# A change to a kernel

A Trainium2 kernel in raw Bass. Each change is traced through the code before it is run; then its result is given, and at the end why.

## The inputs

From the reference program:

~~~python
D_MODEL = 1024
BATCH = 1
SEQ = 256
DEPTH = 2
CHUNK = 64
N_META = 16
NORM_EPS = 1e-6
HEAD_DIM = 64
MIX_WIDTH = D_MODEL
ATTN_HEADS = MIX_WIDTH // 2 // HEAD_DIM
KV_HEADS = ATTN_HEADS // 4
Q_PER_KV = ATTN_HEADS // KV_HEADS
ATTN_Q = ATTN_HEADS * HEAD_DIM
ATTN_KV = KV_HEADS * HEAD_DIM
ATTN_COLS = ATTN_Q + 2 * ATTN_KV
WINDOW = 128
WINDOW_CHUNKS = WINDOW // CHUNK
RWKV_HEADS = MIX_WIDTH // 4 // HEAD_DIM
RWKV_W = RWKV_HEADS * HEAD_DIM
W_RANK = 64
A_RANK = 64
G_RANK = 128
RWKV_COLS = 3 * RWKV_W + W_RANK + A_RANK + G_RANK
GN_EPS = 64e-5
CONV_CH = MIX_WIDTH - ATTN_Q - RWKV_W
CONV_K = 31
CONV_COLS = 2 * CONV_CH
IN_COLS = ATTN_COLS + RWKV_COLS + CONV_COLS
PEER_HEADS = 8
N_KEYS = 128
N_EXPERTS = N_KEYS * N_KEYS
PEER_TOPK = 16
PEER_QDIM = 256
PEER_HALF = PEER_QDIM // 2
PEER_BLOCK = 256
kernel_name = "hymba_rwkv7_conformer_swa_peer_trunk"
_drawn_inputs = setup_inputs
def setup_inputs(seed: int = 0) -> dict:
    key = jax.random.key(seed)
    ks = iter(jax.random.split(key, 40))
    nrm = lambda shape, scale: jax.random.normal(next(ks), shape, jnp.float32) * scale
    return {
        "x": nrm((BATCH, SEQ, D_MODEL), 1.0),
        "meta": nrm((N_META, D_MODEL), 1.0),
        "norm1_g": 1.0 + nrm((DEPTH, D_MODEL), 0.02),
        "w_in": nrm((DEPTH, D_MODEL, IN_COLS), D_MODEL ** -0.5),
        "q_norm_g": 1.0 + nrm((DEPTH, HEAD_DIM), 0.02),
        "k_norm_g": 1.0 + nrm((DEPTH, HEAD_DIM), 0.02),
        "attn_sinks": nrm((DEPTH, ATTN_HEADS), 0.5),
        "rwkv_mu": 0.5 + nrm((DEPTH, RWKV_COLS), 0.2),
        "rwkv_w0": -1.0 + nrm((DEPTH, RWKV_W), 0.5),
        "rwkv_w_lora": nrm((DEPTH, W_RANK, RWKV_W), 0.1),
        "rwkv_a0": nrm((DEPTH, RWKV_W), 0.1),
        "rwkv_a_lora": nrm((DEPTH, A_RANK, RWKV_W), 0.5 * A_RANK ** -0.5),
        "rwkv_g_lora": nrm((DEPTH, G_RANK, RWKV_W), G_RANK ** -0.5),
        "rwkv_k_k": 0.85 + nrm((DEPTH, RWKV_W), 0.05),
        "rwkv_k_a": 1.0 + nrm((DEPTH, RWKV_W), 0.05),
        "rwkv_r_k": nrm((DEPTH, RWKV_HEADS, HEAD_DIM), 0.1),
        "rwkv_gn_g": 1.0 + nrm((DEPTH, RWKV_W), 0.02),
        "rwkv_gn_b": nrm((DEPTH, RWKV_W), 0.02),
        "conv_w": nrm((DEPTH, CONV_K, CONV_CH), CONV_K ** -0.5),
        "conv_b": nrm((DEPTH, CONV_CH), 0.02),
        "conv_ln_g": 1.0 + nrm((DEPTH, CONV_CH), 0.02),
        "conv_ln_b": nrm((DEPTH, CONV_CH), 0.02),
        "w_out": nrm((DEPTH, MIX_WIDTH, D_MODEL), 0.5 * MIX_WIDTH ** -0.5),
        "norm2_g": 1.0 + nrm((DEPTH, D_MODEL), 0.02),
        "peer_wq": nrm((DEPTH, D_MODEL, PEER_HEADS * PEER_QDIM), D_MODEL ** -0.5),
        "peer_keys": nrm((DEPTH, PEER_HEADS, 2, N_KEYS, PEER_HALF), PEER_HALF ** -0.5),
        "peer_u": nrm((DEPTH, N_EXPERTS, D_MODEL), D_MODEL ** -0.5),
        "peer_v": nrm((DEPTH, N_EXPERTS, D_MODEL), PEER_HEADS ** -0.5),
    }
def setup_inputs(seed=0):
    import zlib
    import numpy as np
    out = dict(_drawn_inputs(seed))
    spreads = {}
    factors = {'q_norm_g': 3.131,
     'k_norm_g': 3.554,
     'rwkv_k_k': 21.988,
     'rwkv_gn_b': 2.805,
     'conv_ln_b': 2.776,
     'attn_sinks': 64.0}
    for name, (base, spread) in spreads.items():
        noise = np.random.default_rng([zlib.crc32(name.encode()), seed]).standard_normal(out[name].shape)
        drawn = base * np.exp(spread * noise) if base else spread * noise
        out[name] = __import__('jax').numpy.asarray(drawn.astype(out[name].dtype))
    for name, factor in factors.items():
        out[name] = (out[name] * factor).astype(out[name].dtype)
    return out
~~~

## The kernel

This version passes the check below. Parts that the changes do not touch are left out, as marked.

~~~python
from contextlib import ExitStack
import numpy as np
import concourse.bass as bass
from concourse import mybir
ALU = mybir.AluOpType
ACT = mybir.ActivationFunctionType
AX = mybir.AxisListType
F32 = mybir.dt.float32
F32R = mybir.dt.float32r
U32 = mybir.dt.uint32
P = 128
D = 1024
DC = D // P
SEQ = 256
NMETA = 16
T = SEQ + NMETA
DEPTH = 2
HD = 64
NORM_EPS = 1e-6
GN_EPS = 64e-5
CHUNK = 64
ZR, ZCU, ZCG, ZQ, ZK, ZV = 0, 8, 10, 12, 16, 17
NZ = 18
NR = 8
RWKV = (6, 7, 2, 3, 4, 5, 0, 1)
LORA_AT, KK_AT, RK_AT = 5, 8, 13
NOUT = D // P
NCH = -(-T // CHUNK)
PAD = NCH * CHUNK - T
TP = NCH * CHUNK
LEVELS = (1, 2, 4, 8, 16, 32)
CONV_K = 31
CPAD = CONV_K - 1
AH = 8
PH = 8
NKEYS = 128
TOPK = 16
NQ = PH * 2
TILES = ((0, NMETA), (NMETA, P), (NMETA + P, P))
NT = len(TILES)
NEG = -3.0e38
FAR = 1.0e30
VEC = dict(norm1=(0, 8), norm2=(8, 8), qg=(16, 1), kg=(17, 1), mu=(18, 8), w0=(26, 2), a0=(28, 2), k_k=(30, 2),
           k_a=(32, 2), r_k=(34, 2), gn_g=(36, 2), gn_b=(38, 2), conv_b=(40, 2), ln_g=(42, 2), ln_b=(44, 2),
           conv_w=(46, 2 * CONV_K), sink=(46 + 2 * CONV_K, AH))
NVEC = 46 + 2 * CONV_K + AH
RES = dict(ident=(0, P), ones=(P, P), iota=(2 * P, P), norm_eps=(3 * P, 1), gn_eps=(3 * P + 1, 1), fold=(3 * P + 2, 32))
NRES = 3 * P + 34
MIX = {}
NMIX = 0
for _name, _n in (("blk", P), ("mask4", 4 * CHUNK), ("id2", CHUNK), ("negm1", CHUNK), ("negm1T", CHUNK),
                  ("mT", (len(LEVELS) - 1) * CHUNK), ("keep", TP), ("distM", NMETA), ("distA", 144), ("distB", 208)):
    MIX[_name] = (NMIX, _n)
    NMIX += _n
NL = 6
NH = 4
UN = 12
AHEAD = 3
NPROJ = NZ + NOUT + NQ
NU0 = NPROJ
NV0 = NU0 + NKEYS
NW = NV0 + NKEYS
NP = NV0 + AHEAD
NLV = NW - NP
OHT = 4
UB = 4
PEEL = 2 * UB
NEXP = NKEYS * NKEYS
NG = 32
TG = T - NG
REP = P // NG
SLOTS = PH * TOPK // REP
ROWS = 5
TAIL = 2
ARENA = P * (T - NG) + 2 * D
DOT_AT = [3 + 7 * m // 4 for m in range(SLOTS)]
SUM_AT = [64 + 7 * m // 4 for m in range(SLOTS)]
GELU_AT = 60
class Layer:
    def __init__(self, l):
        self.last = l == DEPTH - 1
        self.t0 = NMETA if self.last else 0
        self.nt = T - self.t0
        self.nd = self.nt - NG
        self.steps = self.nd // OHT
        self.split = NKEYS - self.steps
        self.quiet = self.split - 4
        self.tiles = [x for x in TILES if x[0] >= self.t0]
        assert self.split % UB == 0 and self.steps % UB == 0
def times(eng, n0, n1, body):
    whole = (n1 - n0) // UN
    if whole:
        with eng.Fori(0, whole) as it:
            for n in range(n0, n0 + UN):
                body(n, it)
    for n in range(n0 + whole * UN, n1):
        body(n, 0)
LAYERS = [Layer(l) for l in range(DEPTH)]
G0 = [sum(LAYERS[m].steps for m in range(l)) for l in range(DEPTH + 1)]
HM0 = [sum(LAYERS[m].steps - 1 for m in range(l)) for l in range(DEPTH + 1)]
GATE_BANKS = (0, 5)
HALF = D // 2
BLOCKS = ((0, 0), (1, 0), (0, 1), (1, 1))
EQ_BANK, IOTA_BANK = 6, 7
PACK = 4
PACKED = TILES[0]
SCN = [[1 if x == PACKED else 4 for x in L.tiles] for L in LAYERS]
SC0 = [sum(sum(SCN[m]) for m in range(l)) for l in range(DEPTH)]
A0 = [sum(2 * len(LAYERS[m].tiles) for m in range(l)) for l in range(DEPTH + 1)]
KEYS_OF = (NMETA, 144, 208)
V_TILES = (("z", 0, P, (0, 0)), ("z", P, 16, (0, 1)), ("vcat", 0, P, (1, 0)), ("vcat", P, 80, (1, 1)))
Q2_AT = [(1, 0, 0, T), (2, 0, 0, T), (7, 0, 0, T), (0, 0, 0, T), (1, T, 0, 512 - T), (2, T, 512 - T, 2 * T - 512)]
WU, WU_DVE = ((0, 2, 3), (2, 2, 4), (4, 1, 7)), 4
YB = ((0, 4, 6), (4, 1, 4))
HALVES = (slice(0, HD), slice(HD, P))
WARM = dict(first=36, norm=14)
SQ_DVE = 6
PE_STEPS = 7
REQUESTS = 6
SLOPES = [2.0 ** (-8.0 * (h + 1) / AH) for h in range(AH)]
# ... lines 121 to 129 left out
    def put(name, a):
        a = np.asarray(a, np.float32)
        mix[:a.shape[0], MIX[name][0]:MIX[name][0] + MIX[name][1]] = a.reshape(a.shape[0], -1)
# ... lines 133 to 135 left out
    both = lambda a: np.concatenate([a, a], 0)
# ... lines 137 to 144 left out
    def dist(q0, keys):
        q = q0 + np.arange(P)[:, None]
        k = np.asarray(keys)[None]
        qc, kc = (q - NMETA) // CHUNK, (k - NMETA) // CHUNK
        ok = (k < NMETA) | ((kc <= qc) & (kc >= qc - 1))
        return np.where(ok, np.abs(q - k), FAR)
# ... lines 151 to 154 left out
    def __init__(self, eng, sem):
        self.eng, self.sem, self.n = eng, sem, 0
    def __call__(self, ins):
        ins.then_inc(self.sem, 1)
        self.n = self.n + 1
        self.eng.wait_ge(self.sem, self.n)
class Arena:
    def __init__(self, tensor, start=0):
        self.t, self.at = tensor, start
    def take(self, n, parts=P):
        a = self.t[0:parts, self.at:self.at + n]
        self.at += n
        assert self.at <= self.t.shape[1], self.at
        return a
def splits(n):
    return [(a, min(P, n - a)) for a in range(0, n, P)]
def bc(ap, axis, n):
    a = ap.unsqueeze(axis)
    shape = list(a.shape)
    shape[axis] = n
    return a.broadcast_to(shape)
def trunk(nc, h0, vec, res_c, mix_c, lora_c, keys_c, w_c, u_c, v_c, ur_c, out):
    with ExitStack() as ctx:
        def sb(name, cols, dt=F32, parts=P):
            return ctx.enter_context(nc.sbuf_tensor(name, [parts, cols], dt))
        def twice(raw, low, cols):
            with nc.sbuf_tensor(raw, [P, cols], F32) as a:
                pass
            return a, sb(low, cols, F32R)
        def sem(name):
            return ctx.enter_context(nc.semaphore(name))
# ... lines 186 to 195 left out
        zero_t = sb("zeros", P + 2)
        arena_t = sb("arena", ARENA)
        ps = ctx.enter_context(nc.psum_tensor("ps", [P, 8, 512], F32))
# ... lines 199 to 210 left out
        def act_pair(L, i):
            return act_both[:, i % UB, 0:L.nd], act_both[:, i % UB, L.nd:2 * L.nd]
# ... lines 213 to 220 left out
        def res(name):
            a, n = RES[name]
            return res_t[:, a:a + n]
        ident, ones, iota, fold = res("ident"), res("ones"), res("iota"), res("fold")
        def vcol(l, name, i=0, parts=slice(0, P)):
            a = VEC[name][0] + i
            return vecs[parts, l, a:a + 1]
        A = Arena(arena_t)
# ... lines 229 to 236 left out
        def two(n=T):
            return A.take(2 * n).rearrange("p (j t) -> p j t", j=2)
# ... lines 239 to 268 left out
        ti, tt_, xm = (a.rearrange("p j (c t) -> p j c t", c=NCH) for a in (be, ka, t3))
# ... lines 270 to 274 left out
        Z = Arena(z_t)
# ... lines 276 to 285 left out
        C = Arena(pq_t)
# ... lines 287 to 300 left out
        def mix(name, parts=P):
            a, n = MIX[name]
            return mix_m[0:parts, a:a + n]
# ... lines 304 to 310 left out
        s_zero = sem("zeros_set")
# ... lines 312 to 343 left out
        s_ti = sem("inverse_ready")
# ... lines 345 to 347 left out
        s_up = sem("update_in_psum")
# ... lines 349 to 403 left out
        def after(steps):
            next(steps, None)
        def groups(l):
            for i, (s, q) in enumerate((s, q) for s in range(NT) if TILES[s] in LAYERS[l].tiles for q in range(2)):
                yield A0[l] + i, s, q, KEYS_OF[s], kcat if s == 2 else qn[:, 4, :]
        def high_of(l, n):
            at = (l * NW + n) % NH * D
            return whi_t[:, at:at + D]
        def low_of(l, n, t):
            at = (l * NW + n) % NL * D
            return t[:, at:at + D]
# ... lines 415 to 423 left out
            def load(l, n, src, it=0):
                slot = (l * NW + n) % NL
                if l or n >= NL:
                    sp.wait_ge(s_use, l * NW + n - NL + 1 + UN * it)
                sp.dma_start(wraw_t[:, slot * D:(slot + 1) * D], src).then_inc(s_w[slot], 16)
# ... lines 429 to 439 left out
                sp.wait_ge(s_xn, (2 * l + 2) * DC)
                sp.dma_start(keys.rearrange("p m n -> p (m n)"), keys_c[l]).then_inc(s_keys, 16)
                for first, src in ((NU0, u_c), (NV0, v_c)):
                    times(sp, first, first + NKEYS, lambda n, it: load(l, n, src[l, UN * it + n - first], it))
            for b, (tt, hh) in enumerate(BLOCKS):
                sp.wait_ge(s_don[b % 2], b // 2 + 1)
                sp.dma_start(out[tt * P:(tt + 1) * P, hh * HALF:(hh + 1) * HALF],
                             done_t[:, b * HALF:(b + 1) * HALF]).then_inc(s_out, 16)
            sp.wait_ge(s_out, 16 * len(BLOCKS))
        @block.gpsimd
        def _(pool):
            nc.gpsimd.memset(zero_t[:, :], 0.0).then_inc(s_zero, 1)
            g = nc.gpsimd
            link = Link(pool, s_gl)
            def low(l, n, it=0):
                pool.wait_ge(s_hi, l * NW + n + 1 + UN * it)
                g.tensor_tensor(low_of(l, n, wlo_t), low_of(l, n, wraw_t), high_of(l, n).bitcast(F32),
                                ALU.subtract).then_inc(s_lo, 1)
            def lows(l, n0, n1):
                times(pool, n0, n1, lambda n, it: low(l, n, it))
            for l in range(DEPTH):
                lows(l, 0 if l == 0 else AHEAD, NZ + AHEAD)
                pool.wait_ge(s_ea, l * (NZ + NQ) + ZQ)
                link(g.memset(cu[:, :, 0:CPAD], 0.0))
                link(g.tensor_tensor(cu[:, :, CPAD:CPAD + T], z[:, ZCU:ZCU + 2, 1:T + 1], cacc[:, :, :], ALU.mult))
                for k in range(CONV_K):
                    for j in range(2):
                        dst = cacc if k == 0 else ctmp
                        ins = g.tensor_scalar(dst[:, j, :], cu[:, j, k:k + T], vcol(l, "conv_w", j * CONV_K + k),
                                              vcol(l, "conv_b", j) if k == 0 else None, ALU.mult,
                                              *((ALU.add,) if k == 0 else ()))
                        if j == 0:
                            ins.then_inc(s_gl, 1)
                            link.n += 1
                        else:
                            link(ins)
                    if k:
                        ins = g.tensor_tensor(cacc[:, :, :], cacc[:, :, :], ctmp[:, :, :], ALU.add)
                        link(ins) if k < CONV_K - 1 else ins.then_inc(s_conv, 1)
                lows(l, NZ + AHEAD, NP)
                pool.wait_ge(s_ix, l + 1)
                pool.wait_ge(s_use, l * NW + NV0)
                pool.wait_ge(s_gm, G0[l + 1])
                for k in range(2 * SLOTS):
                    n = 2 * SLOTS * l + k
                    if n >= ROWS:
                        pool.wait_ge(s_rf, n - ROWS + 1)
                    g.indirect_dma_start(
                        rows[n % ROWS], None, tables[k // SLOTS],
                        bass.IndirectOffsetOnAxis(g_idx[:, k % SLOTS:k % SLOTS + 1], 0)).then_inc(s_row[n % ROWS], 16)
                if l < DEPTH - 1:
                    for n in range(AHEAD):
                        low(l + 1, n)
        @block.scalar
        def _(act):
            link = Link(act, s_al)
            req = [0]
            done = [0]
            def asked():
                req[0] += 1
                act.wait_ge(s_ar, req[0])
            def root(a, pieces=None, scale=1.0, eps=0.0):
                for dst, src in pieces or ((a, a),):
                    ins = nc.scalar.activation(dst, src, ACT.Sqrt, scale=scale, bias=eps)
                return ins
            def rsqrt(a, pieces=None, scale=1.0, eps=0.0):
                for dst, src in pieces or ((a, a),):
                    ins = nc.scalar.activation(dst, src, ACT.Ln, scale=scale, bias=eps)
                link(ins)
                return nc.scalar.activation(a, a, ACT.Exp, scale=-0.5)
            def norm_scale(l, k):
                act.wait_ge(s_ss, 2 * l + k + 1)
                root(var, ((var, ps[:, 0, 0:T]),), 1.0 / D, res("norm_eps")).then_inc(s_rs, 1)
            def high(l, n, it=0):
                if n >= NW:
                    l, n = l + 1, n - NW
                if l == DEPTH:
                    return
                act.wait_ge(s_w[(l * NW + n) % NL], 16 * (UN // NL) * it + 16 * ((l * NW + n) // NL + 1))
                if l or n >= NH:
                    act.wait_ge(s_use, l * NW + n - NH + 1 + UN * it)
                nc.scalar.copy(high_of(l, n), low_of(l, n, wraw_t)).then_inc(s_hi, 1)
            def x_high(l, k, src, t0=0, chunks=range(DC)):
                for c in chunks:
                    if k != 1:
                        act.wait_ge(s_xn, (2 * l + k // 2) * DC + c + 1)
                    nc.scalar.copy(xh[:, c, t0:T], src[:, c, t0:T]).then_inc(s_xh, 1)
            def square(l, k, c):
                act.wait_ge(s_ed, l * NOUT + c + 1) if k else act.wait_ge(s_hd, DC * (l - 1) + c + 1)
                nc.scalar.activation(sq[:, c, :], h[:, c, :], ACT.Square).then_inc(s_sq, 1)
            def squares(l):
                if l:
                    for c in range(DC):
                        square(l, 0, c)
                else:
                    for half in range(2):
                        w = slice(half * DC // 2, (half + 1) * DC // 2)
                        act.wait_ge(s_h0[half], 16)
                        nc.scalar.activation(sq[:, w, :], h[:, w, :], ACT.Square).then_inc(s_sq, DC // 2)
            def evacuate(l, n, dst, nt):
                high(l, n + AHEAD)
                act.wait_ge(s_use, l * NW + n + 1)
                nc.scalar.copy(dst, ps[:, 1 + n % 2, 0:nt]).then_inc(s_ea, 1)
            def evacuate_stay(l, n):
                c = RWKV[n]
                high(l, n + AHEAD)
                if n == 0:
                    act.wait_ge(s_om, l + 1)
                act.wait_ge(s_use, l * NW + n + 1)
                nc.scalar.activation(zs[:, c, :], ps[:, 1 + n % 2, 0:T], ACT.Identity,
                                     scale=stay[:, c:c + 1]).then_inc(s_ea, 1)
# ... lines 551 to 589 left out
            for l in range(DEPTH):
                L = LAYERS[l]
# ... lines 592 to 606 left out
                for j in range(2):
                    nc.scalar.activation(ea[:, j, :], ps[:, 3 + j, 0:T], ACT.Sigmoid,
                                         bias=vcol(l, "w0", j)).then_inc(s_ag, 1)
                for j in range(2):
                    nc.scalar.activation(aa[:, j, :], ps[:, 5 + j, 0:T], ACT.Sigmoid,
                                         bias=vcol(l, "a0", j)).then_inc(s_ag, 1)
                for j in range(2):
                    nc.scalar.copy(gg[:, j, :], ps[:, 7 if j == 0 else 0, 0:T]).then_inc(s_ag, 1)
                act.wait_ge(s_zs, NR * l + 4)
                for j in range(2):
                    nc.scalar.activation(t2[:, j, :], zs[:, 2 + j, :], ACT.Square,
                                         scale=vcol(l, "k_k", j)).then_inc(s_k2, 1)
                for n in range(LORA_AT, NR):
                    evacuate_stay(l, n)
# ... lines 621 to 647 left out
                for b in range(len(LEVELS) - 1):
                    for j in range(2):
                        act.wait_ge(s_x, 2 * (len(LEVELS) - 1) * l + 2 * b + j + 1)
                        src = ps[:, 3 + j, 0:NCH * CHUNK].rearrange("p (c t) -> p c t", c=NCH)
                        nc.scalar.copy(xm[:, j], src).then_inc(s_xc, 1)
                    for _ in range(5):
                        after(steps)
# ... lines 655 to 703 left out
                def gelu(i, it):
                    high(l, NU0 + i + AHEAD, it)
                    act.wait_ge(s_use, l * NW + NU0 + i + 1 + UN * it)
                    nc.scalar.activation(hid[l][:, bass.ds(UN * it + i, 1), :].squeeze(1),
                                         ps[:, 1 + i % UB, 0:L.nd], ACT.Gelu_apprx_tanh).then_inc(s_gelu, 1)
# ... lines 709 to 724 left out
                def act_high(i, it=0):
                    act.wait_ge(s_use, l * NW + NV0 + i - UB + 1 + UN * it)
                    nc.scalar.copy(act_pair(L, i)[0],
                                   hid[l][:, bass.ds(UN * it + i, 1), :].squeeze(1)).then_inc(s_ah, 1)
                def highs(i, it):
                    high(l, NV0 + i + AHEAD, it)
                    act_high(i + AHEAD, it)
                act.wait_ge(s_gm, G0[l + 1])
                for i in range(AHEAD):
                    act_high(i)
                times(act, 0, GELU_AT, highs)
                act.wait_ge(s_rf, 2 * SLOTS * l + SLOTS)
                nc.scalar.activation(g_dot, g_dot, ACT.Gelu_apprx_tanh).then_inc(s_gg, 1)
                times(act, GELU_AT, NKEYS - AHEAD, highs)
                for i in range(AHEAD):
                    high(l, NW + i)
                if L.last:
                    for b in (0, 2):
                        act.wait_ge(s_ot, b // 2 + 1)
                        nc.scalar.copy(done_t[:, b * HALF:(b + 1) * HALF], ps[:, b, :]).then_inc(s_don[0], 1)
        @block.tensor
        def _(pe):
            def mm(out_, lhsT, rhs, start, stop):
                return nc.tensor.matmul(out_, lhsT, rhs, start=start, stop=stop, skip_group_check=True)
            req = [0]
            def asked():
                req[0] += 1
                pe.wait_ge(s_pe, req[0])
            def warm(n, bank):
                for _ in range(n):
                    mm(ps[:, bank, 0:P], zero_t[:, 0:P], zero_t[:, 0:P], True, True)
            def square_sums(l, k):
                if k:
                    pe.wait_ge(s_qa, (SQ_DVE - 1) * (l + 1))
                for c in (0, *range(SQ_DVE, DC)) if k else range(DC):
                    pe.wait_ge(s_sq, (2 * l + k) * DC + c + 1)
                    last = mm(ps[:, 0, 0:T], ones, sq[:, c, :], c == 0, c == DC - 1)
                last.then_inc(s_ss, 1)
            def tile(l, n, out_of, hi_of, lo_of, it=0, ready=None):
                a, b = whi[:, (l * NW + n) % NH], wlo[:, (l * NW + n) % NL]
                pe.wait_ge(s_lo, l * NP + n + 1 + UN * it)
                for c in range(DC):
                    if ready:
                        ready(c)
                    mm(out_of(c), a[:, c, :], hi_of(c), c == 0, False)
                    mm(out_of(c), a[:, c, :], lo_of(c), False, False)
                    last = mm(out_of(c), b[:, c, :], hi_of(c), False, c == DC - 1)
                last.then_inc(s_use, 1)
            def project(l, n, t0=0, it=0, bank=None, nt=None, ready=None):
                t1_ = T if nt is None else t0 + nt
                o = ps[:, 1 + n % 2 if bank is None else bank, 0:t1_ - t0]
                tile(l, n, lambda c: o, lambda c: xh[:, c, t0:t1_], lambda c: xl[:, c, t0:t1_], it, ready)
            def attention(l):
                pe.wait_ge(s_q2, l + 1)
                pe.wait_ge(s_ea, l * (NZ + NQ) + NZ)
                for c, (bank, at, t0, n) in enumerate(Q2_AT):
                    last = mm(ps[:, bank, at:at + n], blk, sq[:, min(c, 4), t0:t0 + n], True, True)
                last.then_inc(s_q2s, 1)
                yield
# ... lines 784 to 792 left out
                def scores(n, s, q, nk, kt):
                    r = slice(q * HD, (q + 1) * HD)
                    q0, nq = TILES[s]
                    for c in range(4):
                        last = mm(ps[0:nq, 1 + c // 2, (c % 2) * nk:(c % 2 + 1) * nk], qn[r, c, q0:q0 + nq],
                                  kt[r, 0:nk], True, True)
                    last.then_inc(s_ts, 1)
# ... lines 800 to 827 left out
            def x_split(l, k):
                return lambda c: pe.wait_ge(s_xl, (3 * l + k) * DC + c + 1)
            for l in range(DEPTH):
# ... lines 831 to 836 left out
                L = LAYERS[l]
                def proj_in(n):
                    if n >= 2:
                        pe.wait_ge(s_ea, l * (NZ + NQ) + n - 1)
                        if n < NR + 2:
                            pe.wait_ge(s_zs, NR * l + n - 1)
                    project(l, n, ready=None if n else x_split(l, 0))
                for n in range(NZ):
                    if n == LORA_AT:
# ... lines 846 to 848 left out
                        for j in range(2):
                            mm(ps[:, 3 + j, 0:T], lora[0:HD, 0, j * P:(j + 1) * P], th[0:HD, :],
                               True, True).then_inc(s_lora, 1)
                        for j in range(2):
                            mm(ps[:, 5 + j, 0:T], lora[HD:P, 0, j * P:(j + 1) * P], zs[HD:P, 6, :],
                               True, True).then_inc(s_lora, 1)
                        for j in range(2):
                            mm(ps[:, 7 if j == 0 else 0, 0:T], lora[:, 1, j * P:(j + 1) * P], sg[:, :],
                               True, True).then_inc(s_lora, 1)
                    if n == KK_AT:
                        pe.wait_ge(s_ag, 6 * l + 6)
# ... lines 860 to 884 left out
                for c in range(NCH):
# ... lines 886 to 888 left out
                    for j in range(2):
                        for m, a in enumerate((ka, be)):
                            for r in HALVES:
                                mm(ps[r, 5 + c % 2, (j * 4 + 2 * m) * CHUNK:(j * 4 + 2 * m + 2) * CHUNK],
                                   a[r, j, w], alrh[r, :, j, w], True, True)
                        for r in HALVES:
                            last = mm(ps[r, 3 + j, c * CHUNK:(c + 1) * CHUNK], al[r, j, w], be[r, j, w], True, True)
                    last.then_inc(s_gram, 1)
                    if c >= 3:
                        after(steps)
                def product(bank, a, b_, j):
                    for c in range(NCH):
                        for r in HALVES:
                            last = mm(ps[r, bank, c * CHUNK:(c + 1) * CHUNK], a[r, j, c, :], b_[r, j, c, :], True, True)
                    return last
                def quads(out_, a, b_, start=False):
                    for j in range(2):
                        for r in HALVES:
                            last = mm(out_(r, j), a(r, j), b_(r, j), start and j == 0, True)
                    return last
                part = lambda bank, c: lambda r, j: ps[r, bank, (2 * c + j) * HD:(2 * c + j + 1) * HD]
                pe.wait_ge(s_qs, l + 1)
                pe.wait_ge(s_grc, NCH * (l + 1))
                for c in range(NCH):
                    last = quads(part(0 if c < 4 else 7, c % 4), lambda r, j: gram[r, c, j, 0, :],
                                 lambda r, j: vtok[r, c, j, :], c % 4 == 0)
                last.then_inc(s_x0, 1)
                nlev = len(LEVELS) - 1
                for b in range(nlev):
                    for j in range(2):
                        pe.wait_ge(s_ti, 2 * nlev * l + 2 * b + j + 1)
                        product(3 + j, cm, ti, j).then_inc(s_x, 1)
                    after(steps)
                    for j in range(2):
                        pe.wait_ge(s_xc, 2 * nlev * l + 2 * b + j + 1)
                        pe.wait_ge(s_tt, 2 * (nlev + 1) * l + 2 * b + j + 1)
                        if b < nlev - 1:
                            product(5 + j, tt_, xm, j).then_inc(s_up, 1)
                        after(steps)
                        if b == 0:
                            pe.wait_ge(s_x0c, 2 * (l + 1))
                        product(7 - 7 * j, xm, tt_, j).then_inc(s_up, 1)
                        after(steps)
                for c in range(NCH - 1):
                    quads(part(5, c), lambda r, j: ktok[r, c, j, :], lambda r, j: vtok[r, c, j, :], c == 0)
                for k, (c0, cn, bank) in enumerate(WU):
                    for j in range(2):
                        pe.wait_ge(s_tt, 2 * (nlev + 1) * l + 2 * nlev + j + 1)
                        for c in range(c0, c0 + cn):
                            for r in HALVES:
                                at = (2 * (c - c0) + j) * P
                                last = mm(ps[r, bank, at:at + P].rearrange("p (m n) -> p m n", m=2), tt_[r, j, c, :],
                                          vkb[r, c, 3:5, j, :], True, True)
                    last.then_inc(s_wu, 1)
                for c in range(NCH - 1):
                    quads(part(6, c), lambda r, j: vtok[r, c, j, :], lambda r, j: gram[r, c, j, 1, :], c == 0)
                after(steps)
                def solved(c):
                    for k, (c0, cn, bank) in enumerate(WU):
                        if c0 == c:
                            if bank == WU_DVE:
                                pe.wait_ge(s_wud, l + 1)
                            else:
                                pe.wait_ge(s_wua, (len(WU) - 1) * l + len([x for x in WU[:k + 1] if x[2] != WU_DVE]))
# ... lines 953 to 1006 left out
                for m in range(NOUT):
# ... lines 1008 to 1010 left out
                    else:
                        pe.wait_ge(s_ea, l * (NZ + NQ) + NZ)
                    project(l, n, L.t0, ready=None if m else x_split(l, 1))
                square_sums(l, 1)
                warm(WARM["norm"], 3)
                for m in range(NQ):
                    n = NZ + NOUT + m
                    if m >= 2:
                        pe.wait_ge(s_ea, l * (NZ + NQ) + NZ + m - 1)
                    project(l, n, L.t0, ready=None if m else x_split(l, 2))
                pe.wait_ge(s_xd, l + 1)
# ... lines 1022 to 1025 left out
                pe.wait_ge(s_keys, 16 * (l + 1))
                pe.wait_ge(s_ea, (l + 1) * (NZ + NQ))
                for s, (t0, nt) in enumerate(L.tiles):
                    for g in range(SCN[l][s]):
# ... lines 1030 to 1041 left out
                def hidden(i, it=0):
                    if i >= UB and i - UB <= L.split:
                        pe.wait_ge(s_gelu, l * NKEYS + i - UB + 1 + UN * it)
                    elif i >= UB:
                        pe.wait_ge(s_hm, HM0[l] + i - UB - L.split + UN * it)
                    project(l, NU0 + i, L.t0, it, 1 + i % UB, L.nd)
                def spread(k, it=0):
                    pe.wait_ge(s_oh, G0[l] + k + 1 + UN * it)
                    if k >= 2:
                        pe.wait_ge(s_gm, G0[l] + k - 1 + UN * it)
                    for t in range(OHT):
                        last = mm(ps[:, GATE_BANKS[k % 2], t * P:(t + 1) * P], ohB[:, k % 2, t, :],
                                  ohA[:, k % 2, t, :], True, True)
                    last.then_inc(s_gp, 1)
# ... lines 1056 to 1079 left out
                def hidden_spread(k, it):
                    hidden(L.split + k, it)
                    spread(k, it)
                times(pe, PEEL, L.steps, hidden_spread)
                def output_ready(i, it=0):
                    pe.wait_ge(s_act, l * NKEYS + i + 1 + UN * it)
                    n = NV0 + i
                    if n < NP:
                        pe.wait_ge(s_lo, l * NP + n + 1)
                    else:
                        pe.wait_ge(s_lv, l * NLV + n - NP + 1 + UN * it)
                def chunk(i, c):
                    g = l * NW + NV0 + i
                    mm(ps[:, c, 0:2 * L.nd], whi[:, g % NH, c, :], act_both[:, i % UB, 0:2 * L.nd], i == 0, True)
                    return mm(ps[:, c, 0:L.nd], wlo[:, g % NL, c, :], act_pair(L, i)[0], False, True)
                def output(i, it=0):
                    output_ready(i, it)
                    for c in range(DC):
                        last = chunk(i, c)
                    last.then_inc(s_use, 1)
# ... lines 1100 to 1123 left out
        def _(dve):
# ... lines 1125 to 1127 left out
            def ask_pe(ins):
                ins.then_inc(s_pe, 1)
                npe[0] += 1
            def ask_pe_and_wait(ins):
                ask_pe(ins)
                dve.wait_ge(s_pe, npe[0])
            def pe_done():
                npd[0] += 1
                dve.wait_ge(s_pd, npd[0])
            def act_done(n=1):
                nad[0] += n
                dve.wait_ge(s_ad, nad[0])
            nrs = [0]
            def scaled(a):
                nrs[0] += 1
                dve.wait_ge(s_rs, nrs[0])
                link(v.reciprocal(a, a))
            def x_low(l, k, src, dst, t0, c):
                dve.wait_ge(s_xh, (3 * l + k) * DC + c + 1)
                v.tensor_tensor(dst[:, c, t0:T], src[:, c, t0:T], xh[:, c, t0:T].bitcast(F32),
                                ALU.subtract).then_inc(s_xl, 1)
            def norm(l, k, t0=0):
                scaled(var)
                for c in range(DC):
                    v.scalar_tensor_tensor(xn[:, c, t0:T], h[:, c, t0:T], vcol(l, "norm2" if k else "norm1", c),
                                           var[:, t0:T], ALU.mult, ALU.mult).then_inc(s_xn, 1)
                    if c:
                        x_low(l, 2 * k, xn, xl, t0, c - 1)
                x_low(l, 2 * k, xn, xl, t0, DC - 1)
            def add_square(l, c):
                dve.wait_ge(s_sq, (2 * l + 1) * DC + c + 1)
                if c > 1:
                    dve.wait_ge(s_qa, (SQ_DVE - 1) * l + c - 1)
                v.tensor_tensor(sq[:, 0, :], sq[:, 0, :], sq[:, c, :], ALU.add).then_inc(s_qa, 1)
            def cms(j, b):
                return v.tensor_tensor(cm[:, j], gram[:, :, j, 2, :], bc(mT[:, b], 1, NCH), ALU.mult)
            def update(bank):
                return ps[:, bank, 0:NCH * CHUNK].rearrange("p (c t) -> p c t", c=NCH)
            def attention(l):
                L = LAYERS[l]
# ... lines 1168 to 1188 left out
                for n, s, q, nk, _ in groups(l):
# ... lines 1190 to 1212 left out
                    link(v.tensor_scalar(nm, m_, -1.0, None, ALU.mult))
                    v.tensor_tensor(es, sink, m_, ALU.subtract).then_inc(s_te, 1)
                    yield
                    yield
# ... lines 1217 to 1221 left out
            for l in range(DEPTH):
# ... lines 1223 to 1227 left out
                L = LAYERS[l]
                at = VEC["mu"][0]
                v.tensor_scalar(stay, vecs[:, l, at:at + NR], -1.0, 1.0, ALU.mult, ALU.add).then_inc(s_om, 1)
                norm(l, 0)
                dve.wait_ge(s_mix, 32 * (l + 1))
                def shift(n):
                    c = RWKV[n]
                    dve.wait_ge(s_ea, l * (NZ + NQ) + n + 1)
                    v.scalar_tensor_tensor(zs[:, c, 1:T], ps[:, 1 + n % 2, 0:T - 1], vcol(l, "mu", c), zs[:, c, 1:T],
                                           ALU.mult, ALU.add).then_inc(s_zs, 1)
                for n in range(6):
                    shift(n)
# ... lines 1240 to 1245 left out
                for j in range(2):
                    link(v.tensor_tensor_scan(cum[:, j, :], keep, lw[:, j, :], 0.0, ALU.mult, ALU.add))
                v.tensor_tensor(lw[:, :, :], cum[:, :, :], lw[:, :, :], ALU.subtract).then_inc(s_ar, 1)
                pe_done()
                for j in range(2):
# ... lines 1251 to 1277 left out
                ask_pe(v.tensor_tensor(rh[:, :, w], dall[:, :, w], r_, ALU.mult))
                dve.wait_ge(s_ea, l * (NZ + NQ) + NZ)
                v.tensor_tensor(sq[:, 0:5, :], z[:, ZQ:ZQ + 5, 1:T + 1], z[:, ZQ:ZQ + 5, 1:T + 1],
                                ALU.mult).then_inc(s_q2, 1)
# ... lines 1282 to 1290 left out
                        after(steps)
                dve.wait_ge(s_grc, NCH * (l + 1))
                for j in range(2):
                    link(v.tensor_tensor(ti[:, j], ps[:, 3 + j, 0:NCH * CHUNK].rearrange("p (c t) -> p c t", c=NCH),
                                         bc(negm1, 1, NCH), ALU.mult))
                    link(v.tensor_tensor(ti[:, j], ti[:, j], bc(id2, 1, NCH), ALU.add))
                    cms(j, 0).then_inc(s_ti, 1)
                    link(v.tensor_tensor(tt_[:, j], gram[:, :, j, 2, :], bc(negm1T, 1, NCH), ALU.mult))
                    v.tensor_tensor(tt_[:, j], tt_[:, j], bc(id2, 1, NCH), ALU.add).then_inc(s_tt, 1)
                for b in range(nlev):
                    last = b == nlev - 1
                    for j in range(2):
                        if not last:
                            dve.wait_ge(s_x, 2 * nlev * l + 2 * b + j + 1)
                            link(cms(j, b + 1))
                    after(steps)
                    for j in range(2):
                        up = (2 * (2 * nlev - 1) * l + 4 * b + 2 * j) if not last else \
                            (2 * (2 * nlev - 1) * l + 4 * b + j - 1)
                        if not last:
                            dve.wait_ge(s_up, up + 1)
                            v.tensor_tensor(ti[:, j], ti[:, j], update(5 + j), ALU.subtract).then_inc(s_ti, 1)
                        after(steps)
                        dve.wait_ge(s_up, up + 2)
                        v.tensor_tensor(tt_[:, j], tt_[:, j], update(7 - 7 * j), ALU.subtract).then_inc(s_tt, 1)
                        after(steps)
                k, (c0, cn, bank) = [(k, x) for k, x in enumerate(WU) if x[2] == WU_DVE][0]
                dve.wait_ge(s_wu, len(WU) * l + k + 1)
                v.tensor_scalar(wu[:, c0:c0 + cn].rearrange("p c j m n -> p (c j m n)"), ps[:, bank, 0:2 * P * cn], -1.0,
                                None, ALU.mult).then_inc(s_wud, 1)
                after(steps)
                def carry(c):
                    dve.wait_ge(s_n, (NCH - 1) * l + c + 1)
                    v.tensor_tensor(state[:, c], ps[:, 5, c * P:(c + 1) * P].rearrange("p (j n) -> p j n", j=2),
                                    bc(dall[:, :, (c + 1) * CHUNK - 1], 2, HD), ALU.mult).then_inc(s_st, 1)
                carry(0)
                dve.wait_ge(s_g, l + 1)
                n = NCH - 2
                v.tensor_tensor(step[:, 1:NCH - 1].rearrange("p c j n -> p (c j) n"),
                                ps[:, 0, P:P * (NCH - 1)].rearrange("p (x n) -> p x n", n=HD), bc(id2, 1, 2 * n),
                                ALU.add).then_inc(s_gc, 1)
                after(steps)
                dve.wait_ge(s_r, l + 1)
                v.tensor_tensor(rh[:, :, CHUNK:TP].rearrange("p j (c t) -> p j c t", c=NCH - 1),
                                ps[:, 3, :].rearrange("p (c j t) -> p j c t", c=NCH - 1, j=2),
                                rh[:, :, CHUNK:TP].rearrange("p j (c t) -> p j c t", c=NCH - 1),
                                ALU.add).then_inc(s_rc, 1)
                for c in range(1, NCH - 1):
                    carry(c)
# ... lines 1340 to 1374 left out
                for m in range(NOUT):
                    dve.wait_ge(s_use, l * NW + NZ + m + 1)
                    v.tensor_tensor(h[:, m, L.t0:T], h[:, m, L.t0:T], ps[:, 1 + (NZ + m) % 2, 0:L.nt],
                                    ALU.add).then_inc(s_ed, 1)
                    if 2 <= m <= SQ_DVE:
                        add_square(l, m - 1)
# ... lines 1381 to 1383 left out
                v.tensor_tensor(xs_rep.rearrange("p (c q t) -> p c q t", c=DC, q=REP),
                                bc(xh[:, :, TG:T].bitcast(F32), 2, REP), bc(xl[:, :, TG:T].bitcast(F32), 2, REP),
                                ALU.add).then_inc(s_xd, 1)
                for s in range(len(L.tiles)):
                    dve.wait_ge(s_sc, SC0[l] + sum(SCN[l][:s + 1]))
# ... lines 1389 to 1392 left out
                    def top16(items, val, idx, src):
                        def each(f):
                            for it_ in items[:-1]:
                                f(*it_).then_inc(s_dl, 1)
                                link.n += 1
                            link(f(*items[-1]))
                        each(lambda *a: v.max(val(*a)[:, 0:8], src(*a)))
                        each(lambda *a: v.max_index(idx(*a)[:, 0:8], val(*a)[:, 0:8], src(*a)))
                        each(lambda *a: v.match_replace(src(*a), val(*a)[:, 0:8], src(*a), NEG))
                        each(lambda *a: v.max(val(*a)[:, 8:16], src(*a)))
                        each(lambda *a: v.max_index(idx(*a)[:, 8:16], val(*a)[:, 8:16], src(*a)))
# ... lines 1404 to 1438 left out
                if l:
                    link(v.tensor_scalar(g_dot, g_dot, float(l * NEXP), None, ALU.add))
                v.scalar_tensor_tensor(g_idx, g_at, float(NKEYS), g_dot, ALU.mult, ALU.add).then_inc(s_ix, 1)
                for s, (t0, nt) in enumerate(L.tiles):
                    nt = min(nt, L.t0 + L.nd - t0)
# ... lines 1444 to 1447 left out
                def matches(k):
                    g = L.t0 + OHT * k
                    if k >= 2:
                        dve.wait_ge(s_gp, G0[l] + k - 1)
                    v.tensor_tensor(ohB[:, k % 2], iota_ps, bc(sel[:, 2, g:g + OHT], 2, P),
                                    ALU.is_equal).then_inc(s_dl, 1)
                    if k:
                        dve.wait_ge(s_oh, G0[l] + k)
                    v.tensor_tensor(eq, iota_ps, bc(sel[:, 1, g:g + OHT], 2, P), ALU.is_equal).then_inc(s_dl, 1)
                    link.n += 2
                def gates(k):
                    g = L.t0 + OHT * k
                    dve.wait_ge(s_dl, link.n)
                    v.tensor_tensor(ohA[:, k % 2], eq, bc(sel[:, 0, g:g + OHT], 2, P), ALU.mult).then_inc(s_oh, 1)
                def tile_gates(k):
                    dve.wait_ge(s_gelu, l * NKEYS + L.split + k + 1)
                    if k:
                        dve.wait_ge(s_gm, G0[l] + k)
                        row = hid[l][:, L.split + k, 0:OHT * k]
                        v.tensor_tensor(row, row, ps[:, 1 + (L.split + k) % UB, 0:OHT * k],
                                        ALU.mult).then_inc(s_hm, 1)
                def apply(k):
                    n = L.split + k + 1
                    w = slice(OHT * k, OHT * (k + 1))
                    gate = ps[:, GATE_BANKS[k % 2], :].rearrange("p (t i) -> p i t", t=OHT)
                    dve.wait_ge(s_gp, G0[l] + k + 1)
                    hv = hid[l][:, 0:n, w]
                    ins = v.tensor_tensor(hv, hv, gate[:, 0:n, :], ALU.mult)
                    if n < NKEYS:
                        ins = v.tensor_copy(hid[l][:, n:NKEYS, w], gate[:, n:NKEYS, :])
                    ins.then_inc(s_gm, 1)
# ... lines 1479 to 1487 left out
                def act_low(i):
                    dve.wait_ge(s_ah, l * NKEYS + i + 1)
                    ah, al_ = act_pair(L, i)
                    v.tensor_tensor(al_, hid[l][:, i, :], ah.bitcast(F32), ALU.subtract).then_inc(s_act, 1)
                def weight_low(i):
                    n = NV0 + i
                    dve.wait_ge(s_hi, l * NW + n + 1)
                    v.tensor_tensor(low_of(l, n, wlo_t), low_of(l, n, wraw_t), high_of(l, n).bitcast(F32),
                                    ALU.subtract).then_inc(s_lv, 1)
                def landed(k):
                    n = 2 * SLOTS * l + k
                    dve.wait_ge(s_row[n % ROWS], 16 * (n // ROWS + 1))
                    return rows[n % ROWS]
                def expert_dot(m):
                    r = landed(m)
                    v.tensor_tensor_reduce(r, r, xs_rep, 1.0, 0.0, ALU.mult, ALU.add,
                                           g_dot[:, m:m + 1]).then_inc(s_rf, 1)
                def expert_sum(m):
                    if m == 0:
                        dve.wait_ge(s_gg, l + 1)
                        link(v.tensor_tensor(g_dot, g_dot, g_gate, ALU.mult))
                    r = landed(SLOTS + m)
                    if m == 0:
                        v.tensor_scalar(g_sum, r, g_dot[:, 0:1], None, ALU.mult).then_inc(s_rf, 1)
                    else:
                        dve.wait_ge(s_rf, 2 * SLOTS * l + SLOTS + m)
                        v.scalar_tensor_tensor(g_sum, r, g_dot[:, m:m + 1], g_sum, ALU.mult, ALU.add).then_inc(s_rf, 1)
                for i in range(AHEAD):
                    act_low(i)
# ... lines 1517 to 1523 left out
                for c in range(DC):
# ... lines 1525 to 1529 left out
                    link(v.tensor_tensor(hc, hc, ps[:, c, 0:L.nd], ALU.add))
                    v.tensor_tensor(ha, ha, ps[:, c, L.nd:2 * L.nd + NG], ALU.add).then_inc(s_hd, 1)
                if L.last:
                    for b in (1, 3):
# ... lines 1534 to 1537 left out
def weight_tiles(w):
    n = w.shape[1] // P
    return w.reshape(DC, P, n, P).transpose(2, 1, 0, 3).reshape(n, P, D)
# ... lines 1541 to 1554 left out
        def put(name, value):
            at, n = VEC[name]
            vec[:, l, at:at + n] = value
# ... lines 1558 to 1577 left out
def kernel(**inputs):
    import concourse.bacc as bacc
    from concourse.bass_utils import run_bass_kernel_spmd
    arrays = {k: np.ascontiguousarray(a) for k, a in lay_out(inputs).items()}
    nc = bacc.Bacc("TRN2", target_bir_lowering=False, num_devices=1)
    aps = {k: nc.dram_tensor(k, a.shape, mybir.dt.from_np(a.dtype), kind="ExternalInput").ap()
           for k, a in arrays.items()}
    out = nc.dram_tensor("out", (SEQ, D), F32, kind="ExternalOutput").ap()
    trunk(nc, out=out, **aps)
    got = run_bass_kernel_spmd(nc, [arrays], core_ids=[0]).results[0]["out"]
    return got.reshape(1, SEQ, D)
~~~

## The check

Each version is built for the chip and then run in the instruction-level simulator with its race detector on. The run must end, and the outputs must be finite and agree with the reference within bounds. A version can fail by a data race, a semaphore race, a deadlock, NaN or inf, wrong values, a read of memory that it has not written, or a refusal by the build. The simulator fills memory that was never written with NaN and refuses most reads of bytes that still belong to an earlier tile.

## Change 1, to the kernel above

~~~diff
--- before.py
+++ after.py
@@ -31,6 +31,7 @@
 LEVELS = (1, 2, 4, 8, 16, 32)
 CONV_K = 31
 CPAD = CONV_K - 1
+IDLE = 2
 AH = 8
 PH = 8
 NKEYS = 128
@@ -458,7 +459,7 @@
             def lows(l, n0, n1):
                 times(pool, n0, n1, lambda n, it: low(l, n, it))
             for l in range(DEPTH):
-                lows(l, 0 if l == 0 else AHEAD, NZ + AHEAD)
+                lows(l, 0 if l == 0 else AHEAD, NZ)
                 pool.wait_ge(s_ea, l * (NZ + NQ) + ZQ)
                 link(g.memset(cu[:, :, 0:CPAD], 0.0))
                 link(g.tensor_tensor(cu[:, :, CPAD:CPAD + T], z[:, ZCU:ZCU + 2, 1:T + 1], cacc[:, :, :], ALU.mult))
@@ -466,8 +467,7 @@
                     for j in range(2):
                         dst = cacc if k == 0 else ctmp
                         ins = g.tensor_scalar(dst[:, j, :], cu[:, j, k:k + T], vcol(l, "conv_w", j * CONV_K + k),
-                                              vcol(l, "conv_b", j) if k == 0 else None, ALU.mult,
-                                              *((ALU.add,) if k == 0 else ()))
+                                              vcol(l, "conv_b", j) if k == 0 else 0.0, ALU.mult, ALU.add)
                         if j == 0:
                             ins.then_inc(s_gl, 1)
                             link.n += 1
@@ -476,7 +476,7 @@
                     if k:
                         ins = g.tensor_tensor(cacc[:, :, :], cacc[:, :, :], ctmp[:, :, :], ALU.add)
                         link(ins) if k < CONV_K - 1 else ins.then_inc(s_conv, 1)
-                lows(l, NZ + AHEAD, NP)
+                lows(l, NZ, NP)
                 pool.wait_ge(s_ix, l + 1)
                 pool.wait_ge(s_use, l * NW + NV0)
                 pool.wait_ge(s_gm, G0[l + 1])
@@ -753,6 +753,9 @@
             def warm(n, bank):
                 for _ in range(n):
                     mm(ps[:, bank, 0:P], zero_t[:, 0:P], zero_t[:, 0:P], True, True)
+            def fill(n):
+                for _ in range(n):
+                    mm(ps[:, 6, NCH * CHUNK:NCH * CHUNK + P], zero_t[:, 0:P], zero_t[:, 0:P], False, True)
             def square_sums(l, k):
                 if k:
                     pe.wait_ge(s_qa, (SQ_DVE - 1) * (l + 1))
@@ -916,10 +919,12 @@
                 nlev = len(LEVELS) - 1
                 for b in range(nlev):
                     for j in range(2):
+                        fill(IDLE)
                         pe.wait_ge(s_ti, 2 * nlev * l + 2 * b + j + 1)
                         product(3 + j, cm, ti, j).then_inc(s_x, 1)
                     after(steps)
                     for j in range(2):
+                        fill(2 * IDLE)
                         pe.wait_ge(s_xc, 2 * nlev * l + 2 * b + j + 1)
                         pe.wait_ge(s_tt, 2 * (nlev + 1) * l + 2 * b + j + 1)
                         if b < nlev - 1:
~~~

### Trace

1. The diff, hunk by hunk.
 - Constant `IDLE = 2`.
 - `lows(l, ..., NZ + AHEAD)` becomes `lows(l, ..., NZ)`: GpSimd order, `s_hi`, `s_lo`, `wlo_t`.
 - The conv `tensor_scalar` always carries a second operation, with 0.0 as the scalar for k > 0: `cu`, `cacc`, `ctmp`.
 - The later `lows(l, NZ + AHEAD, NP)` becomes `lows(l, NZ, NP)`.
 - New `fill(n)`: n matmuls of zeros into `ps[:, 6, NCH * CHUNK:NCH * CHUNK + P]`, with start False.
 - Two calls in the inverse levels: `fill(IDLE)` before the `s_ti` wait, `fill(2 * IDLE)` before the `s_xc` wait.

2. Count of `s_lo`. NZ = 18, NOUT = 8 and NQ = 16 give NPROJ = 42, NV0 = 42 + 128 = 170 and NP = 173. In layer 0 the calls cover 0..17 and 18..172, which is 173 increments. In layer 1 they cover 3..17 and 18..172, after the 3 made at the end of layer 0. Totals still agree with `l * NP + n + 1`.

3. Do the three delayed tiles close a wait cycle? PE input projections use n = 0..17 and wait for `s_lo` up to `l * NP + 18`, all issued before the conv. Tiles 18, 19 and 20 serve the output projection. The conv needs `s_ea` at `34 * l + 12`. ACT supplies this from PE tiles 0..11, whose low halves come before the conv in Pool order. `high(l, n + AHEAD)` waits for use of tile n + 3 - 4, an already projected tile, and does not wait for Pool. The printed lines contain no cycle.

4. Can the delayed `low` read or write a reused slot? Raw slot 18 % 6 = 0 (in layer 0) is reloaded for tile 24 only after `s_use` reaches `l * NW + 19`. That use comes after PE waited for the low half of tile 18. Its high slot, 18 % 4 = 2, is overwritten for tile 22 under the same use count of 19. The low slot last held tile 12. `low` waits for `s_hi` 19, and that copy waited for `s_use` 15, so tile 12 is finished. The rotation is safe.

5. Does the conv now start too early? Pool previously needed `s_hi` 21 before it; it now needs 18, from the evacuation of tile 14. The conv reads `z[:, 8:10]` and `cacc`, and its own wait names 12 evacuations. The lines writing the gate into `cacc`, and the lines placing `cu` and `ctmp` in memory, are left out; no fault follows from the printed ones. At k = 0 the write of `cacc` follows the linked multiplication that reads it.

6. Is the altered scalar operation legal and equal? k = 0 already uses multiply and add with two pointers. For k = 1..30 one pointer and one fp32 immediate are used, and adding 0.0 leaves finite products as they were. `ctmp` is SBUF, reachable by GpSimd. The increments remain one on j = 0 and one linked on j = 1.

7. Bounds and source of `fill`. T = 272, so NCH = 5 and NCH * CHUNK = 320. Columns 320..447 lie inside bank 6, which has 512. `zero_t` has 130 columns and is set by Pool before its first work; `warm` already uses it. The PE wait on `s_zero` is not printed, but far earlier matmuls depend on Pool's later increments of `s_lo`, which follow a `low` that Pool issued after the memset. Since `warm` reads the same bytes, the fill adds no new source.

8. Does start False add to undefined data? Gram chunks c = 1 and 3 write `ps[r, 5 + c % 2, ...]` at block indices 0..7 of 64 columns, so all 512 columns of bank 6 hold finite values. Zeros are added to these, or written where a bit is clear. No printed consumer takes 320..447 between there and the later `quads(part(6, c), ...)`, whose c = 0 starts with first-matmul clearing. The gram copies are behind `s_grc` = `5 * (l + 1)`. Values and bits are harmless.

9. Who else touches bank 6 during the levels? PE writes it by `product(5 + j, tt_, xm, j)` at j = 1, b < 4. DVE reads it by `v.tensor_tensor(ti[:, j], ti[:, j], update(5 + j), ALU.subtract).then_inc(s_ti, 1)`, columns 0..319. The columns are disjoint from the fill. The Trainium skill's PSUM page says that two engines on one bank and quadrant at once collide even at disjoint columns, so the order must hold per bank.

10. Layer 0, b = 0. First-loop fills follow the `s_grc` wait, and DVE has not yet read bank 6 for an update. In the second loop, both `s_ti` waits (1 and 2) have passed. At j = 1, `fill(4)` comes before `product(6, ...)`, so no reader exists yet. Then `product(6, ...)` makes `s_up` 3 and `product(0, ...)` makes it 4.

11. Layer 0, b = 1. After `product(0, ...)` PE goes through `after(steps)` and then `fill(2)`. Only after the fill does it meet `pe.wait_ge(s_ti, 3)`, and at j = 1 `pe.wait_ge(s_ti, 4)`. DVE starts its bank 6 read once `s_up` is 3, and signals its end by `s_ti` 4. Thus both first-loop fills, at j = 0 and at j = 1, precede the wait that covers that read. Could `s_ti` 3 cover it? No: that increment belongs to the bank 5 update.

12. Could an earlier wait close it? PE's waits in b = 0, second loop, j = 1 are `s_xc` 2, `s_tt` 2 and `s_x0c` 2. `s_tt` 2 is the initial value of `tt_` at j = 1, before the update. None implies that the `s_up` 3 reader ended. The steps in `after(steps)` are attention pieces, partly left out; their visible waits concern scores, and may order some trips by chance.

13. Middle and last trips. At b = 2, 3 and 4 the same pattern has fills before `s_ti` 2b + 2 while DVE may read bank 6 for level b - 1. The second-loop fills are safe, because `s_ti` 2b + 2 has then passed. The exposure occurs four times a layer, in two fills each. After `product(0, ...)`, ten short matmuls of 64 columns, the fill can start while the DVE read of 320 fp32 PSUM elements is running, so the overlap is likely in time too.

14. Weighing. The reordered lows and the altered scalar form close. The fill gives correct values, but its writes to bank 6 at b >= 1 are not ordered with DVE's read of that bank. The forecast is a PSUM bank conflict at the first fill of level 1. The remaining doubt is whether unseen attention steps happen to order them, or whether the detector works by column.

Verdict before the run: it fails with a data race (chance of passing: 27 in 100).

### Result

The version failed with a data race.

~~~text
PsumBankConflict: PSUM bank conflict (core 0): DVE READ(ps) and the earlier PE WRITE(ps) both use PSUM bank 6, partitions 0-31, and nothing orders them: the earlier instruction is PE instruction #752 and engine DVE is only synchronized with PE instructions through #728.
Prior Instruction I-5803 :  PE Matmult out=[dt.float32@ps_set+3392:[[4096, 128], [1, 128]]] in=[dt.float32@zeros_set:[[130, 128], [1, 128]], dt.float32@zeros_set:[[130, 128], [1, 128]]] start_tensor_calc=False stop_tensor_calc=True tile_size=(128, 128) tile_position=(0, 0) 
Current Instruction I-13024 : DVE TensorTensor wait:S[update_in_psum]>=3 out=[dt.float32@arena_set+15742:[[32768, 128], [1, 320]]] in=[dt.float32@arena_set+15742:[[32768, 128], [1, 320]], dt.float32@ps_set+3072:[[4096, 128], [1, 320]]] op=AluOpType.subtract  update:S[inverse_ready]++1
~~~

## Trying a fix

Step 11 found this. Offset 3392 is bank 6, column 320: PE #752 is a level 1 `fill(IDLE)` matmul. The DVE subtraction reads bank 6 after `s_up` 3, synchronized only through PE #728. Early fills need a bank whose readers PE already waited for: `3 + j` after level 0.

~~~diff
--- before.py
+++ after.py
@@ -754,7 +754,7 @@
                 for _ in range(n):
                     mm(ps[:, bank, 0:P], zero_t[:, 0:P], zero_t[:, 0:P], True, True)
-            def fill(n):
+            def fill(n, bank=6):
                 for _ in range(n):
-                    mm(ps[:, 6, NCH * CHUNK:NCH * CHUNK + P], zero_t[:, 0:P], zero_t[:, 0:P], False, True)
+                    mm(ps[:, bank, NCH * CHUNK:NCH * CHUNK + P], zero_t[:, 0:P], zero_t[:, 0:P], False, True)
             def square_sums(l, k):
                 if k:
@@ -920,5 +920,5 @@
                 for b in range(nlev):
                     for j in range(2):
-                        fill(IDLE)
+                        fill(IDLE, 3 + j if b else 6)
                         pe.wait_ge(s_ti, 2 * nlev * l + 2 * b + j + 1)
                         product(3 + j, cm, ti, j).then_inc(s_x, 1)
~~~

For b >= 1, the previous level's `s_xc` waits put both ACT reads of banks 3 and 4 before these fills. `product(3 + j, ...)` follows them and clears their bits again. Level 0 and second-loop fills stay in bank 6, where no update read is pending. No count changes. The remaining risk is an unseen attention access to banks 3 or 4, or a layer 1 hazard from the reordered conv; both seem unlikely. Chance of passing: 86 in 100.

The patched version passed the check.

The run confirms that no bank conflict is left in the simulator; the patched version was not run on a chip. The patch cures the fault: all fills keep their number and their place before the waits, no wait is added, and only the first-loop fills from level 1 on change bank. No other printed place needs mending. That attention leaves banks 3 and 4 alone was a guess at left-out lines.

## Why change 1 failed

The rule is the one in step 9, from the Trainium skill's PSUM page: two engines are kept apart by bank and quadrant, so disjoint columns do not help. Before the change, PE's next printed write to bank 6 after a level's update product was the next level's `product(5 + j, tt_, xm, j)` at j = 1, or, after level 3, the later `quads(part(6, c), ...)`. Both come behind the next level's wait for `s_ti` 2b + 2 (b being that next level, in layer 0), which covers DVE's read. The change put the first-loop fills ahead of that wait. On a chip the failing version risks `PSUM_COLLISION` and wrong data in the read, by that skill page; not run.

The trace in hindsight. The forecast was right. Step 11 decided it, and step 12's conclusion excluded the other waits. The `s_lo`, `s_up` and `s_ti` values and the slots recount as the trace gives them. One detail of step 12 is wrong: the only PE waits printed in `attention` are on `s_q2` and `s_ea`, and none concerns the scores; its conclusion stands. The result settles both doubts of step 14: the left-out attention steps did not order this pair, and the detector works by bank, not by column. Step 5 rested partly on left-out lines, since the writer of the gate and the placement of `cu` and `ctmp` are not shown; the patched version passed with the reordered lows and the altered scalar form in place. Step 13's "the overlap is likely in time too" was an estimate that the message neither confirms nor needs.

To carry over. When filler matmuls are added ahead of a wait, check every other engine's read or write of the same PSUM bank and quadrant, whatever the columns, and see whether the wait that covers that access comes before or after the filler.
